# A change to a kernel

A Trainium2 kernel in Tile. Each change is traced through the code before it is run; then its result is given, and at the end why.

## The inputs

From the reference program:

~~~python
D_MODEL = 2048
BATCH = 1
SEQ = 256
DEPTH = 1
CHUNK = 64
N_HEADS_M = 4
HEAD_DIM_M = 256
D_M = N_HEADS_M * HEAD_DIM_M
N_HEADS_SB = 8
HEAD_DIM_SB = 128
D_SB = N_HEADS_SB * HEAD_DIM_SB
CONV_W = 4
D_FF = 5632
D_PLE = 256
Q_BLOCK = 128
ALPHA = (2.0 * DEPTH) ** 0.25
BETA = (8.0 * DEPTH) ** -0.25
LN_EPS = 1e-5
NEG_BIG = -1e30
F_BIAS_LO = 3.0
F_BIAS_HI = 6.0
IN_COLS = 4 * D_M + 2 * N_HEADS_M + 3 * D_SB + 2 * D_MODEL
kernel_name = "hybrid_mlstm_stickbreaking_macaron_deepnorm"
_drawn_inputs = setup_inputs
def setup_inputs(seed: int = 0) -> dict:
    key = jax.random.key(seed)
    ks = jax.random.split(key, 24)
    f32 = jnp.float32
    def nrm(k, shape, scale):
        return jax.random.normal(k, shape, f32) * scale
    col_scale = jnp.concatenate([
        jnp.ones((2 * D_M,), f32), jnp.full((D_M,), BETA, f32),
        jnp.ones((D_M + 2 * N_HEADS_M + 2 * D_SB,), f32), jnp.full((D_SB,), BETA, f32),
        jnp.ones((2 * D_MODEL,), f32)])
    f_bias = jnp.linspace(F_BIAS_LO, F_BIAS_HI, N_HEADS_M, dtype=f32)
    b_gates_m = jnp.concatenate([nrm(ks[5], (DEPTH, N_HEADS_M), 0.1),
                                 f_bias[None, :] + nrm(ks[6], (DEPTH, N_HEADS_M), 0.1)], axis=-1)
    return {
        "x": nrm(ks[0], (BATCH, SEQ, D_MODEL), 1.0),
        "p": nrm(ks[1], (DEPTH, BATCH, SEQ, D_PLE), 1.0),
        "ffn1_w1": nrm(ks[2], (DEPTH, D_MODEL, D_FF), D_MODEL ** -0.5),
        "ffn1_w3": nrm(ks[3], (DEPTH, D_MODEL, D_FF), D_MODEL ** -0.5),
        "ffn1_w2": nrm(ks[4], (DEPTH, D_FF, D_MODEL), BETA * D_FF ** -0.5),
        "ln1_g": 1.0 + nrm(ks[7], (DEPTH, D_MODEL), 0.02),
        "ln1_b": nrm(ks[8], (DEPTH, D_MODEL), 0.02),
        "w_in": nrm(ks[9], (DEPTH, D_MODEL, IN_COLS), D_MODEL ** -0.5) * col_scale,
        "b_gates_m": b_gates_m,
        "conv_m": nrm(ks[10], (DEPTH, CONV_W, 2 * D_M), CONV_W ** -0.5),
        "norm_m": 1.0 + nrm(ks[11], (DEPTH, D_M), 0.02),
        "w_up_m": nrm(ks[12], (DEPTH, D_M, D_MODEL), BETA * D_M ** -0.5),
        "w_up_sb": nrm(ks[13], (DEPTH, D_SB, D_MODEL), BETA * D_SB ** -0.5),
        "w_out": nrm(ks[14], (DEPTH, D_MODEL, D_MODEL), BETA * D_MODEL ** -0.5),
        "ln2_g": 1.0 + nrm(ks[15], (DEPTH, D_MODEL), 0.02),
        "ln2_b": nrm(ks[16], (DEPTH, D_MODEL), 0.02),
        "ffn2_w1": nrm(ks[17], (DEPTH, D_MODEL, D_FF), D_MODEL ** -0.5),
        "ffn2_w3": nrm(ks[18], (DEPTH, D_MODEL, D_FF), D_MODEL ** -0.5),
        "ffn2_w2": nrm(ks[19], (DEPTH, D_FF, D_MODEL), BETA * D_FF ** -0.5),
        "ln3_g": 1.0 + nrm(ks[20], (DEPTH, D_MODEL), 0.02),
        "ln3_b": nrm(ks[21], (DEPTH, D_MODEL), 0.02),
        "w_ple_gate": nrm(ks[22], (DEPTH, D_MODEL, D_MODEL), D_MODEL ** -0.5),
        "w_ple_proj": nrm(ks[23], (DEPTH, D_PLE, D_MODEL), D_PLE ** -0.5),
    }
def setup_inputs(seed=0):
    import zlib
    import numpy as np
    out = dict(_drawn_inputs(seed))
    spreads = {}
    factors = {'ln1_g': 3.088,
     'ln1_b': 2.885,
     'norm_m': 8.0,
     'ln2_g': 3.022,
     'ln2_b': 3.196,
     'ln3_g': 3.201,
     'ln3_b': 3.073}
    for name, (base, spread) in spreads.items():
        noise = np.random.default_rng([zlib.crc32(name.encode()), seed]).standard_normal(out[name].shape)
        drawn = base * np.exp(spread * noise) if base else spread * noise
        out[name] = jnp.asarray(drawn.astype(out[name].dtype))
    for name, factor in factors.items():
        out[name] = (out[name] * factor).astype(out[name].dtype)
    return out
~~~

## The kernel

This version passes the check below. Parts that the changes do not touch are left out, as marked.

~~~python
import heapq
from contextlib import ExitStack
import concourse.bass as bass
import concourse.tile as tile
from concourse import mybir
from concourse._compat import with_exitstack
F32 = mybir.dt.float32
F32R = mybir.dt.float32r
ACT = mybir.ActivationFunctionType
ALU = mybir.AluOpType
P = 128
S = 256
TT = S // P
D = 2048
FF = 5632
HM, DM = 4, 256
HS, DS = 8, 128
PLE = 256
ALPHA = 2.0 ** 0.25
EPS = 1e-5
COL = 512
PAGES = 51
TEMP_BUFS = 6
HELD = {"ffn": (11, 6), "mix": (6, 6), "woven": (9, 6), "wide": (11, 6)}
RAW_EDGE, SPLIT_EDGE = 4, 11
EDGE = 6
AHEAD = 3
PSUM_BUFS = 8
SKEW = 6
HEAD = 20
WARM = 5
WARM2 = 2
TURN_GAP = 3.4
BANK_GAP = 3.0
STICK_GAP = 12.0
GATED_GAP = 16.0
DELAY = {
    "alpha": 24.0, "away": 5.0, "sig": 5.0, "form": 18.0, "ln_turn": 3.6, "ln_step": 2.1, "gb": 14.0, "h": 8.0, "silu": 6.0, "late": 9.0, "last": 5.0, "rest": 1.2, "mt": 3.2,
    "sbt": 4.6, "g0": 3.0, "g1": 4.0, "g2": 12.0, "cv0": 1.0, "cv1": 5.0, "cv2": 1.3,
    "m0": 4.0, "m1": 4.0, "m2": 2.0, "m3": 4.6, "m4": 4.6, "sa": 1.4, "s0": 6.5, "s1a": 4.0, "s1": 4.5, "s2": 3.0, "s3": 5.0, "s4": 5.5,
}
class Sched:
    def __init__(self):
        self.now = 0.0
        self.heap = []
        self.count = 0
        self.slots = []
    def spawn(self, gen, delay=0.0):
        self.count += 1
        heapq.heappush(self.heap, (self.now + delay, self.count, gen))
    def slot(self, delay, gap):
        due = self.now + delay
        for t in sorted(self.slots):
            if abs(t - due) < gap - 1e-9:
                due = t + gap
        self.slots = [t for t in self.slots if t > self.now - gap] + [due]
        return due - self.now
    def spaced(self, gen, delay, gap):
        self.spawn(gen, self.slot(delay, gap))
    def step(self):
        due, _, gen = heapq.heappop(self.heap)
        try:
            delay = next(gen)
        except StopIteration:
            return
        self.count += 1
        heapq.heappush(self.heap, (max(due, self.now) + delay, self.count, gen))
    def run(self):
        while self.heap and self.heap[0][0] <= self.now + 1e-9:
            self.step()
    def until(self, ready):
        while not ready():
            assert self.heap, "nothing left to run"
            self.step()
class ActT:
    def __init__(self, alloc, forms=None, later=False):
        self.alloc, self.soon = alloc, forms is not None and not later
        self.forms, self.whole = forms, {}
        self.tiles = {}
        self.left = {}
    def get(self, c, tt):
        if (c, tt) not in self.tiles:
            self.tiles[c, tt] = self.alloc()
            self.left[c, tt] = 4
        return self.tiles[c, tt]
    def mark(self, c, tt, n):
        self.left[c, tt] -= n
    def ready(self, c, tt):
        return self.left.get((c, tt)) == 0
class Raw:
    def __init__(self, src, cols):
        self.src, self.cols, self.tile, self.early = src, cols, None, False
class Weight:
    def __init__(self, raw, loads, frees, make=None, after=None):
        self.raw, self.loads, self.frees, self.make, self.after = raw, loads, frees, make, after
        self.cols, self.uses, self.index, self.made, self.soon = raw.cols, 0, None, False, []
        self.by_load = False
class Unit:
    def __init__(self, tile, tt, acc, act, chunk, sub, start, stop, done):
        self.tile, self.cols, self.tt, self.acc = tile, tile.cols, tt, acc
        self.act, self.chunk, self.sub = act, chunk, sub
        self.start, self.stop, self.done, self.onto = start, stop, done, False
        tile.uses += 1
class Boundary:
    pass
class Mode:
    def __init__(self, name):
        self.name = name
def weave(main, side):
    n = sum(u.cols for u in main if isinstance(u, Unit))
    out, at, seen = [], 0, 0
    for u in main:
        out.append(u)
        if isinstance(u, Unit):
            seen += u.cols
            while at < len(side) and at * n < seen * len(side):
                out.append(side[at])
                at += 1
    return out
def flat(pairs):
    return [u for p in pairs for u in p]
def skewed(pairs):
    return [p[0] for p in pairs] + [p[1] for p in pairs]
@with_exitstack
def kernel_body(
    ctx: ExitStack,
    tc: tile.TileContext,
    x, p, ffn1_w1, ffn1_w3, ffn1_w2, ln1_g, ln1_b, w_in, b_gates_m, conv_m, norm_m,
    w_up_m, w_up_sb, w_out, ln2_g, ln2_b, ffn2_w1, ffn2_w3, ffn2_w2, ln3_g, ln3_b,
    w_ple_gate, w_ple_proj, out,
):
    nc = tc.nc
    x, out = x[0], out[0]
    p = p[0, 0]
    w_in, w_out, w_up_m, w_up_sb = w_in[0], w_out[0], w_up_m[0], w_up_sb[0]
    consts = ctx.enter_context(tc.tile_pool(name="consts", bufs=1))
    dram_pool = ctx.enter_context(tc.tile_pool(name="dram", bufs=1, space=bass.MemoryType.DRAM))
    page_pool = ctx.enter_context(tc.tile_pool(name="page", bufs=PAGES))
    temp_pool = ctx.enter_context(tc.tile_pool(name="temp", bufs=TEMP_BUFS))
    small = ctx.enter_context(tc.tile_pool(name="small", bufs=4))
    ps_pool = ctx.enter_context(tc.tile_pool(name="ps", bufs=PSUM_BUFS, space=bass.MemoryType.PSUM))
    ctx.enter_context(tc.manual_schedule())
    sched = Sched()
    temps = [0]
    def temp():
        sched.until(lambda: temps[0] < TEMP_BUFS)
        temps[0] += 1
        return temp_pool.tile([P, COL], F32, name="temp", tag="temp")
    def drop(n=1):
        temps[0] -= n
    def bank(delay):
        return sched.slot(delay, BANK_GAP)
    def misc(shape):
        return ps_pool.tile(shape, F32, name="ms", tag="ps")
    def big(shape=(P, 1024)):
        return page_pool.tile(list(shape), F32, name="big", tag="page")
    def act_tile():
        return page_pool.tile([P, 2, 4, P], F32R, name="actT", tag="page")
    tables = {ACT.Silu: "silu_and_others", ACT.Sigmoid: "sigmoid_and_others", ACT.Sqrt: "sqrt_and_others",
              ACT.Exp: "natural_log_exp_and_others", ACT.Ln: "natural_log_exp_and_others"}
    table = [None]
    def use_table(func):
        if func in tables and tables[func] != table[0]:
            table[0] = tables[func]
            nc.scalar.preload_act_table_set(table[0])
    def activate(out, in_, func, **kw):
        use_table(func)
        nc.scalar.activation(out, in_, func, **kw)
    ones = consts.tile([P, P], F32, name="ones")
    nc.vector.memset(ones[:], 1.0)
    ident = consts.tile([P, P], F32, name="ident")
    nc.gpsimd.affine_select(ident[:], ones[:], pattern=[[-1, P]], compare_op=ALU.is_equal,
                            fill=0.0, base=0, channel_multiplier=1)
    eps = consts.tile([P, 1], F32, name="eps")
    nc.vector.memset(eps[:], EPS)
    res = {(t, k): big() for t in range(TT) for k in range(2)}
    def xres(t, c0, n=COL):
        return res[t, c0 // 1024][:, c0 % 1024:c0 % 1024 + n]
    def load_x(c, t):
        nc.sync.dma_start(out=xres(t, c * COL), in_=x[t * P:(t + 1) * P, c * COL:(c + 1) * COL])
    away = dram_pool.tile([S, D], F32, name="away")
    def put_away(t, k):
        nc.sync.dma_start(out=away[t * P:(t + 1) * P, k * 1024:(k + 1) * 1024], in_=res.pop((t, k))[:])
        return
        yield
    def bring_back():
        for k in range(2):
            for t in range(TT):
                res[t, k] = big()
                nc.sync.dma_start(out=res[t, k][:], in_=away[t * P:(t + 1) * P, k * 1024:(k + 1) * 1024])
    tri = consts.tile([P, P], F32R, name="tri")
# ... lines 192 to 194 left out
    def make_tri():
        nc.scalar.copy(tri[:], lower)
        drop()
    bound = consts.tile([P, 1 + P], F32, name="bound")
    nc.vector.memset(bound[:], 3.0e38)
    nc.gpsimd.affine_select(bound[:], bound[:], pattern=[[1, 1 + P]], compare_op=ALU.is_ge,
                            fill=0.0, base=-1, channel_multiplier=-1)
    def split_psum(hi, lo, ps):
        nc.scalar.copy(hi, ps)
        nc.vector.tensor_tensor(out=lo, in0=ps, in1=hi, op=ALU.subtract)
    def transposed(src, act, c, t):
        ps = misc([P, 4, P])
        for k in range(4):
            nc.tensor.transpose(ps[:, k], src[:, k * P:(k + 1) * P], ident[:])
        dst = act.get(c, t)
        nc.scalar.copy(dst[:, 0], ps[:])
        if act.soon:
            if c not in act.whole:
                act.whole[c] = big()
            nc.scalar.copy(act.whole[c][:, t * COL:(t + 1) * COL], ps.rearrange("q k s -> q (k s)"))
        nc.vector.tensor_tensor(out=dst[:, 1], in0=ps[:], in1=dst[:, 0], op=ALU.subtract)
        act.mark(c, t, 4)
        if act.soon and all(act.ready(c, h) for h in range(TT)):
            sched.spawn(form_turn(act, c), DELAY["form"] + 5.0 * c)
    def form_turn(act, c):
        a = [act.whole[c][:, t * COL:(t + 1) * COL] for t in range(TT)]
        s12, s34 = temp(), temp()
        l, r = slice(0, 2 * P), slice(2 * P, 4 * P)
        nc.vector.tensor_tensor(out=s12[:, l], in0=a[1][:, r], in1=a[1][:, l], op=ALU.subtract)
        nc.vector.scalar_tensor_tensor(out=s12[:, r], in0=s12[:, l], scalar=-1.0, in1=a[0][:, l],
                                       op0=ALU.mult, op1=ALU.subtract)
        nc.vector.tensor_tensor(out=s34[:, l], in0=a[0][:, l], in1=a[1][:, l], op=ALU.subtract)
        nc.vector.tensor_tensor(out=s34[:, r], in0=a[0][:, r], in1=s12[:, r], op=ALU.add)
        yield 4.0
        for h, src in enumerate((s12, s34)):
            dst = act.forms.get(c, h)
            split_psum(dst[:, 0], dst[:, 1], src.rearrange("q (k s) -> q k s", s=P))
            drop()
            act.forms.mark(c, h, 4)
    def forms_later(act, c):
        act.whole[c] = big()
        for t in range(TT):
            hi, lo = (act.tiles[c, t][:, k].rearrange("q k s -> q (k s)") for k in range(2))
            nc.vector.tensor_tensor(out=act.whole[c][:, t * COL:(t + 1) * COL], in0=hi, in1=lo, op=ALU.add)
        yield 4.0
        yield from form_turn(act, c)
    def rows_of(w, r, col0, cols):
        ranges = col0 if isinstance(col0, list) else [(col0, cols)]
        return Raw([w[r:r + 2 * P, c:c + n].rearrange("(k p) c -> p k c", p=P) for c, n in ranges], cols)
    def plain(raw):
        return Weight(raw, [raw], [raw])
    def group(w, rows, col0, cols, act, done):
        accs = [{} for _ in range(TT)]
        pairs = []
        for i, r in enumerate(rows):
            tile = plain(rows_of(w, r, col0, cols))
            pairs.append([Unit(tile, t, accs[t], act, r // COL, r % COL // P,
                               i == 0, i == len(rows) - 1, done) for t in range(TT)])
        return pairs
    def seven(wa, ca, wb, cb, rows, cols, act, done, loaded):
        n = rows // (4 * P)
        accs = {m: {} for m in range(1, 8)}
        accs[2] = accs[1]
        def unit(m, i, tile, src, half, sub):
            return Unit(tile, half, accs[m], src, i, sub, i == 0 and m != 2, i == n - 1,
                        lambda ps, t, m=m: done(m, ps))
        def plus(out, a, b):
            def make():
                nc.vector.tensor_tensor(out=out.tile[:, :, :cols], in0=a.tile[:, :, :cols], in1=b.tile[:, :, :cols],
                                        op=ALU.add)
            return make
        def plus_load(out, src):
            def make():
                nc.gpsimd.dma_start(out=out.tile[:, :, :cols], in_=src, accum_op=ALU.add)
            return make
        one, rest, then = [], [], []
        for i in range(n):
            b11, b12, b22, b21 = (rows_of(w, (4 * i + sub) * P, c, cols)
                                  for w, c, sub in ((wa, ca, 0), (wb, cb, 0), (wb, cb, 2), (wa, ca, 2)))
            m1 = Weight(b11, [b11], [])
            if i in loaded[0]:
                m5 = Weight(b11, [], [], plus_load(b11, b12.src[0]), m1)
                m5.by_load = True
                m1.soon.append(m5)
            else:
                m5 = Weight(b11, [b12], [], plus(b11, b11, b12), m1)
            if i in loaded[1]:
                assert i in loaded[0]
                m7 = Weight(b12, [b12], [b12], plus_load(b12, b22.src[0]), m1)
                m7.by_load = b12.early = True
                (m6 if i else m1).soon.append(m7)
            else:
                m7 = Weight(b12, [b12, b22] if i in loaded[0] else [b22], [b12], plus(b12, b12, b22),
                            m1 if i in loaded[0] else m5)
            m6 = Weight(b11, [b22] if i in loaded[1] else [], [], plus(b11, b11, b22), m5)
            m2 = Weight(b21, [], [b21])
            m4 = Weight(b11, [b21], [b11], plus(b11, b11, b21), m6)
# ... lines 292 to 294 left out
            then += [unit(4, i, m4, act, 1, 2), unit(2, i, m2, act, 0, 2)]
            then[-1].onto = True
        first = []
        for i in range(n):
            first += one[i + 1:i + 2] + rest[i]
        return one[:1], first, then
    def in_line(pairs):
        out = []
        for head, first, then in pairs:
            at = max(len(out) - 4, 0)
            out = out[:at] + head + out[at:] + first + then
        return out
    def both7(w, ca, cb, act, dest, ready, loaded):
        r, held = {}, {}
        def put(k, t, a, b, op):
            nc.vector.tensor_tensor(out=r[k, t], in0=a, in1=b, op=op)
        def rest():
            u = r[0, 1]
            put(0, 1, held[7], u, ALU.add)
            z = r[1, 1] = dest(1, 1)
            nc.vector.scalar_tensor_tensor(out=z, in0=u, scalar=-1.0, in1=held[5],
                                           op0=ALU.mult, op1=ALU.subtract)
            ready(1, 1)
            return
            yield
        def done(m, ps):
            held[m] = ps
            if m == 1:
                r[0, 1] = dest(0, 1)
                nc.scalar.copy(r[0, 1], ps)
            elif m == 2:
                r[0, 0] = dest(0, 0)
                nc.scalar.copy(r[0, 0], ps)
                ready(0, 0)
            elif m == 6:
                r[1, 0] = dest(1, 0)
                put(0, 1, ps, r[0, 1], ALU.add)
                put(1, 0, held[5], r[0, 1], ALU.add)
                sched.spawn(rest(), DELAY["rest"])
            elif m == 4:
                sched.until(lambda: (1, 1) in r)
                put(0, 1, ps, r[0, 1], ALU.add)
                ready(0, 1)
            elif m == 3:
                put(1, 0, ps, r[1, 0], ALU.subtract)
                ready(1, 0)
        return seven(w, ca, w, cb, D, COL, act, done, loaded)
    program = []
    def mode(name):
        program.append(Mode(name))
    def boundary(name):
        program.append(Boundary())
        mode(name)
    class Norm:
        def __init__(self, g, b, act, scale, wait, away=None):
            self.g_in, self.b_in, self.act, self.scale, self.wait, self.away = g, b, act, scale, wait, away
            self.whole = set()
            self.stats, self.half = {}, {}
        def load(self):
# ... lines 354 to 362 left out
            def later():
                ps = misc([P, 32])
                nc.tensor.transpose(ps[:], raw[0:32, 0:P], ident[0:32, 0:32])
                self.gb = small.tile([P, 32], F32, name="gbT", tag="gbT", bufs=2)
                nc.vector.tensor_copy(out=self.gb[:], in_=ps[:])
                drop()
                return
                yield
            sched.spawn(later(), DELAY["gb"])
        def chunk(self, t, c):
            if t not in self.stats:
                self.stats[t] = small.tile([P, 4, 6], F32, name="stats", tag="stats", bufs=2)
            nc.vector.bn_stats(out=self.stats[t][:, c], in_=xres(t, c * COL))
            if c == 3:
                sched.spawn(self.finish(t))
        def finish(self, t):
            mv = small.tile([P, 2], F32, name="mv", tag="mv")
            nc.vector.bn_aggr(out=mv[:], in_=self.stats[t][:])
            rstd = small.tile([P, 1], F32, name="rstd", tag="rstd")
# ... lines 382 to 431 left out
    def scaled(xs):
        activate(xs, xs, ACT.Copy, scale=ALPHA)
        return
        yield
    def ffn(w1, w3, w2, act, norm, skew=True, ahead=()):
        n = FF // COL
        hT = ActT(act_tile)
        def turn(src, c, t):
            transposed(src, hT, c, t)
            drop()
            return
            yield
        def up(c):
            s = {}
            def gate(ps, t):
                s[t] = temp()
                activate(s[t][:], ps, ACT.Silu)
            def hidden(ps, t):
                nc.vector.tensor_tensor(out=s[t][:], in0=ps, in1=s[t][:], op=ALU.mult)
                sched.spaced(turn(s[t], c, t), DELAY["h"] + 2.0 * t, TURN_GAP)
            return group(w1, range(0, D, 2 * P), c * COL, COL, act, gate), group(w3, range(0, D, 2 * P), c * COL, COL, act, hidden)
        def up7(c):
            r, held = {}, {}
            def both(out, a, b, op):
                nc.vector.tensor_tensor(out=out, in0=a, in1=b, op=op)
            def done(m, ps):
                held[m] = ps
                if m == 1:
                    r["u"] = temp()
                    nc.scalar.copy(r["u"][:], ps)
                elif m == 2:
                    r["g0"] = temp()
                    activate(r["g0"][:], ps, ACT.Silu)
                    sched.spawn(late(r["u"], r["v"], r["z"], r["g0"]), DELAY["late" if c < n - 1 else "last"])
                elif m == 6:
                    u, v, z = r["u"], temp(), temp()
                    both(u[:], ps, u[:], ALU.add)
                    both(v[:], held[5], u[:], ALU.add)
                    r["v"], r["z"] = v, z
                    sched.spawn(rest(), DELAY["rest"])
                elif m == 4:
                    sched.until(lambda: "rest" in r)
                    both(r["u"][:], ps, r["u"][:], ALU.add)
                    sched.spawn(silu(r["u"]), DELAY["silu"])
                elif m == 3:
                    both(r["v"][:], ps, r["v"][:], ALU.subtract)
            def rest():
                both(r["u"][:], held[7], r["u"][:], ALU.add)
                both(r["z"][:], held[5], r["u"][:], ALU.add)
                r["rest"] = True
                return
                yield
            def silu(x):
                activate(x[:], x[:], ACT.Silu)
                return
                yield
            def late(u, v, z, g0):
                both(v[:], v[:], g0[:], ALU.mult)
                nc.vector.scalar_tensor_tensor(out=z[:], in0=z[:], scalar=-1.0, in1=u[:], op0=ALU.mult, op1=ALU.mult)
                drop(2)
                sched.spaced(turn(v, c, 0), DELAY["h"], TURN_GAP)
                sched.spaced(turn(z, c, 1), DELAY["h"] + 2.0, TURN_GAP)
                return
                yield
            return seven(w1, c * COL, w3, c * COL, D, COL, act, done, (range(c == 1, 4), range(c == 1, 4)))
        def down(*chunks):
            pairs = []
            for g in range(D // COL):
                def add(ps, t, g=g):
                    xs = xres(t, g * COL)
                    nc.vector.scalar_tensor_tensor(out=xs, in0=ps, scalar=0.5, in1=xs,
                                                   op0=ALU.mult, op1=ALU.add)
                    if n - 1 in chunks:
                        norm.chunk(t, g)
                pairs += group(w2, [c * COL + r for c in chunks for r in (0, 2 * P)], g * COL, COL, hT, add)
            return pairs
# ... lines 508 to 518 left out
    def start(c, t):
        xs = xres(t, c * COL)
        transposed(xs, xT, c, t)
        yield DELAY["alpha"]
        sched.spawn(scaled(xs))
    x1T = ActT(act_tile, ActT(act_tile), True)
    norm1 = Norm(ln1_g[0], ln1_b[0], x1T, None, (24.0, 3.0), put_away)
    ffn(ffn1_w1[0], ffn1_w3[0], ffn1_w2[0], xT, norm1, skew=False, ahead=[lambda: mixer_setup()])
    st = {}
    flags = set()
    def mixer_setup():
# ... lines 530 to 533 left out
        raw = temp()
        nc.sync.dma_start(out=raw[0:64, 0:P], in_=conv_m[0].rearrange("j (b q) -> (j b) q", q=P))
        nc.sync.dma_start(out=raw[64:72, 0:P], in_=norm_m[0].rearrange("(b q) -> b q", q=P))
        st["cw"] = small.tile([P, 72], F32, name="cw", bufs=1)
        st["bi"] = small.tile([HM, 1], F32, name="bi", bufs=1)
        st["bf"] = small.tile([HM, 1], F32, name="bf", bufs=1)
# ... lines 540 to 542 left out
        def later():
            yield DELAY["gb"]
            ps = misc([P, 72])
            nc.tensor.transpose(ps[:], raw[0:72, 0:P], ident[0:72, 0:72])
            nc.vector.tensor_copy(out=st["cw"][:], in_=ps[:])
            drop()
            flags.add("cw")
        sched.spawn(later())
    def wait(*names):
        while not all(f in flags for f in names):
            yield 0.6
    sq0 = 2 * DM * HM + 2 * DM * HM + 2 * HM
    def sb_columns(ps, t, heads):
        n = len(heads) * DS
        stage = temp()
        nc.scalar.copy(stage[:, :n], ps[:, :n])
        sched.spaced(sb_turn(t, stage, heads), DELAY["sbt"], BANK_GAP)
    def sv_dest(k, t):
        if ("sv", t) not in st:
            st["sv", t] = big()
        return st["sv", t][:, k * COL:(k + 1) * COL]
    def sv_ready(k, t):
        flags.update(("sv", t, 4 * k + h) for h in range(4))
    def sb_turn(t, stage, heads):
        ps = misc([P, 4, P])
# ... lines 568 to 579 left out
    def gates_done(ps, t):
        stage_g[t] = small.tile([P, 2 * HM], F32, name="gst", tag="gst", bufs=2)
        nc.scalar.copy(stage_g[t][:], ps[:, 0:2 * HM])
        sb_columns(ps[:, 2 * HM:], t, (0, 1))
        if t == TT - 1:
            sched.spawn(gates(), DELAY["g0"])
    def gates():
        ps = misc([HM, 2, S])
# ... lines 588 to 609 left out
        ps = misc([P, 2, TT, HM])
        for k, src in enumerate((ig, sp)):
            for t in range(TT):
                nc.tensor.transpose(ps[:, k, t], src[:, t * P:(t + 1) * P], ident[0:HM, 0:HM])
        st["a"] = small.tile([P, TT, HM], F32, name="aT", bufs=1)
        st["em"] = small.tile([P, TT, HM], F32, name="em", bufs=1)
# ... lines 616 to 619 left out
    def qk_done(which, g):
        stage = {}
        def done(ps, t):
            stage[t] = temp()
            nc.scalar.copy(stage[t][:], ps)
            if t == TT - 1:
                sched.spawn(conv(which, g, stage), DELAY["cv0"])
        return done
    def conv(which, g, stage):
        yield from wait("cw")
        for e in range(2):
# ... lines 631 to 636 left out
            if ("qk", h) not in st:
                st["qk", h] = page_pool.tile([P, 2, 2, S], F32, name="qk", tag="page")
            acc = temp().rearrange("q (k s) -> q k s", s=S)
            def w(j, k):
                b = j * 16 + 8 * which + 2 * h + k
                return st["cw"][:, b:b + 1]
# ... lines 643 to 655 left out
    def v_done(g):
        def done(ps, t):
            st["v", t, g] = big()[:, 0:2 * (DM + 1)].rearrange("q (h d) -> q h d", d=DM + 1)
            nc.scalar.copy(st["v", t, g][:, :, DM:], ones[:, 0:2].rearrange("q (h d) -> q h d", d=1))
            nc.scalar.copy(st["v", t, g][:, :, 0:DM], ps.rearrange("q (h d) -> q h d", d=DM))
            flags.add(("v", t, g))
        return done
    def mo_dest(k, t):
        if ("mo", t) not in st:
            st["mo", t] = big()
        return st["mo", t][:, k * COL:(k + 1) * COL]
    def sigmoids(parts):
        for a, flag in parts:
            activate(a, a, ACT.Sigmoid)
            flags.add(flag)
        return
        yield
    def in_two(tile, flag):
        have = []
        def ready(k, t):
            have.append((tile(t)[:, k * COL:(k + 1) * COL], flag(k, t)))
            if len(have) % 2 == 0:
                sched.spawn(sigmoids(have[-2:]), DELAY["sig"])
        return ready
    mo_ready = in_two(lambda t: st["mo", t], lambda k, t: ("mo", t, k))
    ymT, ysbT = ActT(act_tile), ActT(act_tile)
    def diag(tl):
        return tl[:, 0:512].rearrange("q (a s) -> q a s", s=S)[:, :, 0:P]
    def causal(tl, strict):
        b = bound[:, 1 - strict:1 - strict + P].rearrange("q (a s) -> q a s", a=1).broadcast_to([P, 2, P])
        nc.vector.tensor_tensor(out=diag(tl), in0=diag(tl), in1=b, op=ALU.min)
    ym_away = dram_pool.tile([2 * TT * P, 2 * 4 * P], F32, name="ymaway")
    def ym_rows(c, t):
        r = (c * TT + t) * P
        return ym_away[r:r + P, :].rearrange("p (k a q) -> p k a q", k=2, a=4)
    def put_ym_away(c, t):
        nc.sync.dma_start(out=ym_rows(c, t), in_=ymT.tiles.pop((c, t))[:].bitcast(F32))
        return
        yield
    def bring_ym_back(units):
        def one(c, t):
            ymT.tiles[c, t] = act_tile()
            nc.sync.dma_start(out=ymT.tiles[c, t][:].bitcast(F32), in_=ym_rows(c, t))
        out = []
        for i in range(0, len(units), 4):
            out += [lambda i=i: one(i // 8, i // 4 % 2)] + units[i:i + 4] if i < 16 else units[i:i + 4]
        return out
    def mlstm(h):
# ... lines 704 to 706 left out
        ps = misc([P, S])
# ... lines 708 to 714 left out
        ps = misc([P, 3 * P])
# ... lines 716 to 722 left out
        mv = small.tile([P, TT, 2], F32, name="hmv", tag="hmv")
        r = small.tile([P, TT], F32, name="hr", tag="hr")
        den = small.tile([P, TT], F32, name="den", tag="den", bufs=2)
# ... lines 726 to 745 left out
        for t in range(TT):
            stats = small.tile([P, 6], F32, name="hst", tag="hst")
            nc.vector.bn_stats(out=stats[:], in_=hs[:, t])
            nc.vector.bn_aggr(out=mv[:, t], in_=stats[:])
        rstd = small.tile([P, TT, 1], F32, name="hrs", tag="hrs")
# ... lines 751 to 767 left out
        ps = misc([P, TT, 2, P])
# ... lines 769 to 775 left out
        for _, src, y, g in parts:
            activate(y, src, ACT.Copy, scale=g)
        for d, _, y, _ in parts:
# ... lines 779 to 790 left out
        ps = misc([P, 3 * P])
# ... lines 792 to 805 left out
        hi, lo = (halves[:, k].rearrange("q a s -> q (a s)") for k in range(2))
# ... lines 807 to 809 left out
        ps = misc([P, 3 * P])
# ... lines 811 to 820 left out
        ps = misc([P, S])
# ... lines 822 to 825 left out
        for dst, src in parts:
            nc.scalar.copy(dst[:, 0], src)
        for dst, src in parts:
# ... lines 829 to 832 left out
    def in_sequence(gens):
        for g in gens:
            yield from g
# ... lines 836 to 843 left out
    def v(g):
        return flat(group(w_in, range(0, D, 2 * P), 2048 + g * COL, COL, x1T, v_done(g)))
    def sb(*heads):
        col0 = [(sq0 + h * DS, 2 * DS) for h in heads[::2]]
        return flat(group(w_in, range(0, D, 2 * P), col0, len(heads) * DS, x1T,
                          lambda ps, t: sb_columns(ps, t, heads)))
    heads = iter(range(HS))
    def lane():
        for h in heads:
            yield from stick(h)
# ... lines 854 to 856 left out
    def gate_done(g, half):
        def done(ps, t):
            if (g, t) not in gt:
                gt[g, t] = big()
            activate(gt[g, t][:, half * COL:(half + 1) * COL], ps, ACT.Sigmoid)
            flags.add(("gate", g, t, half))
        return done
    def merged(g, t):
        return gt[g // 2 * 2, t][:, g % 2 * COL:(g % 2 + 1) * COL]
    def up_done(g, half, last):
        def done(ps, t):
            sched.until(lambda: ("gate", g, t, half) in flags)
            a = gt[g, t][:, half * COL:(half + 1) * COL]
            nc.vector.tensor_tensor(out=a, in0=ps, in1=a, op=ALU.mult)
            if last:
                nc.vector.tensor_tensor(out=merged(g, t), in0=gt[g, t][:, 0:COL], in1=gt[g, t][:, COL:], op=ALU.add)
                if g == 3:
                    sched.spawn(merge_turn(g, t), DELAY["mt"])
        return done
    def merge_turn(g, t):
        transposed(merged(g, t), mergedT, g, t)
        return
        yield
    def branch(g, half):
        return flat(group(w_in, range(0, D, 2 * P), ga0 + half * D + g * COL, COL, x1T, gate_done(g, half)))
    def ups(g, swap=False):
        parts = [flat(group(w_up_m, range(0, HM * DM, 2 * P), g * COL, COL, ymT, up_done(g, 0, swap))),
                 flat(group(w_up_sb, range(0, HS * DS, 2 * P), g * COL, COL, ysbT, up_done(g, 1, not swap)))]
        if swap:
            parts.reverse()
        return parts[0] + parts[1]
    every = (range(4), range(4))
    def gate_dest(g):
        def dest(k, t):
            if (g, t) not in gt:
                gt[g, t] = big()
            return gt[g, t][:, k * COL:(k + 1) * COL]
        return dest
    later = (range(1, 4), range(1, 4))
    def pair(g):
        return both7(w_in, ga0 + g * COL, ga0 + D + g * COL, x1T, gate_dest(g), in_two(lambda t: gt[g, t], lambda k, t: ("gate", g, t, k)), every)
    program.append(lambda: [sched.spawn(lane()) for _ in range(2)])
    program.append(lambda: sched.spawn(in_sequence([gated(h) for h in range(HM)])))
    gate = branch(0, 1)
    main = v(0) + v(1) + sb(8, 9, 2, 3) + sb(10, 11, 4, 5) + [Mode("wide")] + sb(12, 13, 6, 7) + sb(14, 15) + [lambda: sched.spawn(lane())] + branch(0, 0) + gate[:4] + bring_ym_back(gate[4:] + ups(0)) + ups(1) + ups(2)
    mode("woven")
    program.extend(weave(main, in_line([both7(w_in, sq0 + 2 * HS * DS, sq0 + 2 * HS * DS + COL, x1T, sv_dest, sv_ready, later),
                                   both7(w_in, 3072, 3072 + COL, x1T, mo_dest, mo_ready, every), pair(1), pair(2), pair(3)])))
    mode("mix")
    program.append(bring_back)
    program.append(lambda: [sched.spawn(merge_turn(g, t), 1.0 + 2.0 * g + t) for g in range(3) for t in range(TT)])
# ... lines 908 to 910 left out
    def out_done(g):
        def done(ps, t):
            assert (t, g) in norm1.whole
            xs = xres(t, g * COL)
            nc.vector.scalar_tensor_tensor(out=xs, in0=xs, scalar=ALPHA, in1=ps, op0=ALU.mult, op1=ALU.add)
            norm2.chunk(t, g)
        return done
    for g in range(4):
        pairs = group(w_out, range(0, D, 2 * P), g * COL, COL, mergedT, out_done(g))
        if g == 3:
            program.extend(flat(pairs[:-SKEW]) + skewed(pairs[-SKEW:]))
        else:
            program.extend(flat(pairs))
        if g == 1:
            program.append(norm2.load)
    boundary("ffn")
    x3T = ActT(act_tile)
    norm3 = Norm(ln3_g[0], ln3_b[0], x3T, None, (16.0, 4.0))
    ffn(ffn2_w1[0], ffn2_w3[0], ffn2_w2[0], x2T, norm3)
    pT = ActT(act_tile)
    proj = {}
    def load_p():
        for t in range(TT):
            raw = temp()
            nc.sync.dma_start(out=raw[:, 0:PLE], in_=p[t * P:(t + 1) * P])
            sched.spawn(turn_p(raw, t), 8.0)
    def turn_p(raw, t):
        ps = misc([P, 2, P])
        for k in range(2):
            nc.tensor.transpose(ps[:, k], raw[:, k * P:(k + 1) * P], ident[:])
        dst = pT.get(0, t)
        split_psum(dst[:, 0, 0:2], dst[:, 1, 0:2], ps[:])
        pT.mark(0, t, 4)
        drop()
        return
        yield
    def proj_done(g):
        def done(ps, t):
            if (g // 2, t) not in proj:
                proj[g // 2, t] = big()
            nc.scalar.copy(proj[g // 2, t][:, (g % 2) * COL:(g % 2 + 1) * COL], ps)
        return done
    def ple_done(g, n):
        def done(ps, t):
            sched.until(lambda: (t, g) in norm3.whole)
            ys = [temp()[:, :n] for _ in range(COL // n)]
            for k, y in enumerate(ys):
                activate(y, ps[:, k * n:(k + 1) * n], ACT.Sigmoid)
            for k, y in enumerate(ys):
                c0 = g * COL + k * n
                nc.vector.tensor_tensor(out=y, in0=y, in1=proj[c0 // 1024, t][:, c0 % 1024:c0 % 1024 + n], op=ALU.mult)
                nc.vector.tensor_tensor(out=y, in0=y, in1=xres(t, c0, n), op=ALU.add)
                nc.sync.dma_start(out=out[t * P:(t + 1) * P, c0:c0 + n], in_=y)
                drop()
        return done
    at = len(program) - 24
    program.insert(at, load_p)
    for g in range(4):
        program.extend(flat(group(w_ple_proj[0], range(0, PLE, 2 * P), g * COL, COL, pT, proj_done(g))))
    for g, n in enumerate((COL, COL, COL, COL // 2)):
        pairs = group(w_ple_gate[0], range(0, D, 2 * P), g * COL, COL, x3T, ple_done(g, n))
        program.extend(flat(pairs) if n == COL else flat(pairs[:-2]) + skewed(pairs[-2:]))
    def warm(n):
        ps = misc([P, P])
        for _ in range(n):
            nc.tensor.matmul(ps[:], ones[:], ones[:], start=True, stop=True)
    warm(WARM)
    weights, edges, modes = [], [], [(0, "ffn")]
    for u in program:
        if isinstance(u, Boundary):
            edges.append(len(weights))
        elif isinstance(u, Mode):
            modes.append((len(weights), u.name))
        elif isinstance(u, Unit) and u.tile.index is None:
            u.tile.index = len(weights)
            weights.append(u.tile)
    raws = []
    for r in (r for w in weights for r in w.loads):
        raws.insert(len(raws) - (AHEAD if r.early else 0), r)
    splits = {}
    pos = {"load": 0, "split": 0, "at": 0, "raw": 0}
    def at_edge(j):
        return any(-EDGE <= j - e < EDGE for e in edges)
    def limits(j):
        if at_edge(j):
            return RAW_EDGE, SPLIT_EDGE
        return HELD[[m for e, m in modes if e <= j][-1]]
    def pieces(j):
        return [slice(0, 1), slice(1, 2)] if j == 0 else [slice(0, 2)]
    def loads(most=len(raws)):
        while pos["load"] < most and pos["raw"] < (4 if pos["at"] < 6 else limits(pos["split"])[0]):
            j = pos["load"]
            r = raws[j]
            r.tile = page_pool.tile([P, 2, COL], F32, name="raw", tag="page")
            for ks in pieces(j):
                at = 0
                for src in r.src:
                    n = src.shape[-1]
                    nc.sync.dma_start(out=r.tile[:, ks, at:at + n], in_=src[:, ks])
                    at += n
                if j == 0 and ks.start == 0:
                    load_x(0, 1)
            pos["load"] += 1
            pos["raw"] += 1
    def make(j):
        if j >= len(weights):
            return
        w = weights[j]
        if w.after is not None and w.after.index >= pos["split"]:
            return
        if w.make and not w.made and not w.by_load and all(r.tile is not None for r in w.loads):
            w.make()
            w.made = True
    def split_one():
        j = pos["split"]
        w = weights[j]
        make(j)
        assert w.made or not w.make
        r = w.raw.tile[:, :, :w.cols]
        splits[j] = [page_pool.tile([P, 2, COL], F32R, name="split", tag="page") for _ in range(2)]
        hi, lo = (h[:, :, :w.cols] for h in splits[j])
        for ks in pieces(j):
            nc.scalar.copy(hi[:, ks], r[:, ks])
            make(j + 1)
            if weights[min(j + 1, len(weights) - 1)].made or not weights[min(j + 1, len(weights) - 1)].make:
                make(j + 2)
            nc.vector.tensor_tensor(out=lo[:, ks], in0=r[:, ks], in1=hi[:, ks], op=ALU.subtract)
        pos["split"] += 1
        for f in w.soon:
            assert f.raw.tile is not None
            f.make()
            f.made = True
        pos["raw"] -= len(w.frees)
        for r in w.frees:
            r.tile = None
        loads()
    def splits_due():
        most = pos["at"] + 3 if pos["at"] < 8 else len(weights)
        while pos["split"] < most and len(splits) < limits(pos["split"])[1]:
            split_one()
            if at_edge(pos["split"]):
                break
    for c in range(4):
        if c == 0:
            load_x(0, 0)
            loads(1)
        for t in range(TT):
            if c:
                load_x(c, t)
            sched.spawn(start(c, t), max(0.01 * t, 5.2 * c + 1.3 * t - 2.6))
        loads(2 * c + 2)
    sched.run()
    split_one()
    sched.now = 0.02
    sched.run()
    splits_due()
    warm(WARM2)
    make_tri()
    for u in program:
        if isinstance(u, (Boundary, Mode)):
            continue
        if not isinstance(u, Unit):
            u()
            continue
        sched.until(lambda: u.act.ready(u.chunk, u.tt))
        j = u.tile.index
        pos["at"] = max(pos["at"], j)
        while pos["split"] <= j:
            split_one()
        if u.start:
            u.acc["ps"] = ps_pool.tile([P, COL], F32, name="mm", tag="ps")
        ps = u.acc["ps"][:, :u.cols]
        a, w = u.act.tiles[u.chunk, u.tt], splits[j]
        for k in range(2):
            hi, lo = a[:, 0, u.sub + k], a[:, 1, u.sub + k]
            first, last = u.start and k == 0, u.stop and k == 1
            nc.tensor.matmul(ps, hi, w[0][:, k, :u.cols], start=first, stop=False, skip_group_check=u.onto)
            nc.tensor.matmul(ps, hi, w[1][:, k, :u.cols], start=False, stop=False, skip_group_check=u.onto)
            nc.tensor.matmul(ps, lo, w[0][:, k, :u.cols], start=False, stop=last, skip_group_check=u.onto)
        sched.now += 6 * 0.2161 * u.cols / COL
        u.tile.uses -= 1
        if u.tile.uses == 0:
            splits.pop(j)
        if u.stop:
            u.done(ps, u.tt)
        sched.run()
        splits_due()
    assert not sched.heap and not temps[0]
_INS = ["x", "p", "ffn1_w1", "ffn1_w3", "ffn1_w2", "ln1_g", "ln1_b", "w_in", "b_gates_m", "conv_m", "norm_m",
        "w_up_m", "w_up_sb", "w_out", "ln2_g", "ln2_b", "ffn2_w1", "ffn2_w3", "ffn2_w2", "ln3_g", "ln3_b",
        "w_ple_gate", "w_ple_proj"]
_OUTS = [((1, S, D), "float32")]
def kernel(**inputs):
    import numpy as np
    import concourse.bacc as bacc
    from concourse.bass_utils import run_bass_kernel_spmd
    nc = bacc.Bacc("TRN2", target_bir_lowering=False, num_devices=1, dynamic_dma_scratch_size=4096)
    arrays, args = {}, []
    for name in _INS:
        a = np.ascontiguousarray(inputs[name])
        arrays[f"in_{name}_dram"] = a
        args.append(nc.dram_tensor(f"in_{name}_dram", a.shape, mybir.dt.from_np(a.dtype), kind="ExternalInput").ap())
    for i, (shape, dtype) in enumerate(_OUTS):
        dt = mybir.dt.from_np(np.dtype(dtype))
        args.append(nc.dram_tensor(f"out_{i}_dram", shape, dt, kind="ExternalOutput").ap())
    with tile.TileContext(nc) as tc:
        kernel_body(tc, *args)
    r = run_bass_kernel_spmd(nc, [arrays], core_ids=[0])
    return r.results[0]["out_0_dram"]
~~~

## The check

Each version is built for the chip and then run in the instruction-level simulator with its race detector on. The run must end, and the outputs must be finite and agree with the reference within bounds. A version can fail by a data race, a semaphore race, a deadlock, NaN or inf, wrong values, a read of memory that it has not written, or a refusal by the build. The simulator fills memory that was never written with NaN and refuses most reads of bytes that still belong to an earlier tile. Tile gives a tile its slot at its first write; tiles of one tag take their slots in the order in which the code first writes them, while other ready work may be reordered; a deadlock over slots is found when the kernel is built.

## Change 1, to the kernel above

~~~diff
--- before.py
+++ after.py
@@ -19,9 +19,11 @@
 ALPHA = 2.0 ** 0.25
 EPS = 1e-5
 COL = 512
-PAGES = 51
+RAWS = 9
+SPLITS = 12
+PAGES = 51 - RAWS - SPLITS
 TEMP_BUFS = 6
-HELD = {"ffn": (11, 6), "mix": (6, 6), "woven": (9, 6), "wide": (11, 6)}
+HELD = {"ffn": (11, 6), "mix": (6, 6), "woven": (9, 6), "wide": (9, 6)}
 RAW_EDGE, SPLIT_EDGE = 4, 11
 EDGE = 6
 AHEAD = 3
@@ -87,9 +89,24 @@
         self.left[c, tt] -= n
     def ready(self, c, tt):
         return self.left.get((c, tt)) == 0
+class Region:
+    def __init__(self, tile):
+        self.tile, self.free = tile, list(range(tile.shape[1]))
+    def take(self, n, like=None):
+        at = [self.free.pop(0) for _ in range(n)]
+        if like:
+            at.sort(reverse=like[0] > like[1])
+        return at
+    def give(self, pages):
+        self.free += [p for p in pages if p is not None]
+    def sheet(self, n):
+        return self.tile[:, n].rearrange("q (a b) -> q a b", a=2)
+    def both(self, at):
+        a, b = sorted(at)
+        return self.tile[:, a:b + 1:b - a]
 class Raw:
     def __init__(self, src, cols):
-        self.src, self.cols, self.tile, self.early = src, cols, None, False
+        self.src, self.cols, self.tile, self.page, self.early = src, cols, None, None, False
 class Weight:
     def __init__(self, raw, loads, frees, make=None, after=None):
         self.raw, self.loads, self.frees, self.make, self.after = raw, loads, frees, make, after
@@ -139,6 +156,8 @@
     temp_pool = ctx.enter_context(tc.tile_pool(name="temp", bufs=TEMP_BUFS))
     small = ctx.enter_context(tc.tile_pool(name="small", bufs=4))
     ps_pool = ctx.enter_context(tc.tile_pool(name="ps", bufs=PSUM_BUFS, space=bass.MemoryType.PSUM))
+    raw_pages = Region(consts.tile([P, RAWS, 2 * COL], F32, name="raws"))
+    split_pages = Region(consts.tile([P, SPLITS, 2 * COL], F32R, name="splits"))
     ctx.enter_context(tc.manual_schedule())
     sched = Sched()
     temps = [0]
@@ -1001,7 +1020,11 @@
         while pos["load"] < most and pos["raw"] < (4 if pos["at"] < 6 else limits(pos["split"])[0]):
             j = pos["load"]
             r = raws[j]
-            r.tile = page_pool.tile([P, 2, COL], F32, name="raw", tag="page")
+            if raw_pages.free:
+                r.page, = raw_pages.take(1)
+                r.tile = raw_pages.sheet(r.page)
+            else:
+                r.tile = page_pool.tile([P, 2, COL], F32, name="raw", tag="page")
             for ks in pieces(j):
                 at = 0
                 for src in r.src:
@@ -1021,33 +1044,78 @@
         if w.make and not w.made and not w.by_load and all(r.tile is not None for r in w.loads):
             w.make()
             w.made = True
+    held = {}
+    def through(j):
+        w = weights[j]
+        for f in w.soon:
+            assert f.raw.tile is not None
+            f.make()
+            f.made = True
+        pos["raw"] -= len(w.frees)
+        for r in w.frees:
+            raw_pages.give([r.page])
+            r.tile = r.page = None
+    def whole(j):
+        w = weights[min(j, len(weights) - 1)]
+        return w.made or not w.make
+    def ahead(j):
+        make(j)
+        if whole(j):
+            make(j + 1)
     def split_one():
         j = pos["split"]
         w = weights[j]
         make(j)
         assert w.made or not w.make
         r = w.raw.tile[:, :, :w.cols]
-        splits[j] = [page_pool.tile([P, 2, COL], F32R, name="split", tag="page") for _ in range(2)]
+        if len(split_pages.free) > 1:
+            held[j] = split_pages.take(2)
+            splits[j] = [split_pages.sheet(n) for n in held[j]]
+        else:
+            splits[j] = [page_pool.tile([P, 2, COL], F32R, name="split", tag="page") for _ in range(2)]
         hi, lo = (h[:, :, :w.cols] for h in splits[j])
         for ks in pieces(j):
             nc.scalar.copy(hi[:, ks], r[:, ks])
-            make(j + 1)
-            if weights[min(j + 1, len(weights) - 1)].made or not weights[min(j + 1, len(weights) - 1)].make:
-                make(j + 2)
+            ahead(j + 1)
             nc.vector.tensor_tensor(out=lo[:, ks], in0=r[:, ks], in1=hi[:, ks], op=ALU.subtract)
         pos["split"] += 1
-        for f in w.soon:
-            assert f.raw.tile is not None
-            f.make()
-            f.made = True
-        pos["raw"] -= len(w.frees)
-        for r in w.frees:
-            r.tile = None
+        through(j)
+        loads()
+    def two(j):
+        if j == 0 or j + 1 >= len(weights) or at_edge(j) or at_edge(j + 1):
+            return False
+        a, b = weights[j:j + 2]
+        if min(a.cols, b.cols) < COL or None in (a.raw.page, b.raw.page) or a.raw is b.raw:
+            return False
+        ahead(j)
+        return whole(j) and whole(j + 1)
+    def split_two():
+        j = pos["split"]
+        at = [w.raw.page for w in weights[j:j + 2]]
+        his, los = split_pages.take(2, at), split_pages.take(2, at)
+        r, hi, lo = raw_pages.both(at), split_pages.both(his), split_pages.both(los)
+        nc.scalar.copy(hi, r)
+        ahead(j + 2)
+        nc.vector.tensor_tensor(out=lo, in0=r, in1=hi, op=ALU.subtract)
+        for k in range(2):
+            held[j + k] = [his[k], los[k]]
+            splits[j + k] = [split_pages.sheet(n) for n in held[j + k]]
+        pos["split"] += 2
+        for k in range(2):
+            through(j + k)
         loads()
     def splits_due():
         most = pos["at"] + 3 if pos["at"] < 8 else len(weights)
-        while pos["split"] < most and len(splits) < limits(pos["split"])[1]:
-            split_one()
+        while pos["split"] < most:
+            room = limits(pos["split"])[1] - len(splits)
+            if pos["split"] + 1 < most and two(pos["split"]):
+                if room < 2 or len(split_pages.free) < 4:
+                    break
+                split_two()
+            elif room < 1:
+                break
+            else:
+                split_one()
             if at_edge(pos["split"]):
                 break
     for c in range(4):
@@ -1091,6 +1159,7 @@
         u.tile.uses -= 1
         if u.tile.uses == 0:
             splits.pop(j)
+            split_pages.give(held.pop(j, []))
         if u.stop:
             u.done(ps, u.tt)
         sched.run()
~~~

### Trace

1. The hunks in order.
- Constants: `RAWS = 9`, `SPLITS = 12`, `PAGES` 51 → 30 (tag "page"); the raw limit of mode "wide" 11 → 9.
- `Region`: a free list over dim 1 of one tile; `sheet` views one page, `both` views two by a stepped slice. `Raw` gains `page`.
- Two tiles in `consts`: "raws" [128, 9, 1024] F32, "splits" [128, 12, 1024] F32R.
- `loads`: raw weights go to a region page, else to tag "page".
- `through`, `whole`, `ahead` factored out; `split_one` takes region pages; new `two`, `split_two`; `splits_due` tries pairs.
- Main loop: split pages are given back when `uses == 0`.

2. SBUF space. Each page is 1024 × 4 = 4096 bytes per partition. Before: 51 × 4096 = 208896. After: (30 + 9 + 12) × 4096 = 208896. The total is unchanged.

3. Operands. `both([5,2])` sorts to a=2, b=5, slice `2:6:3`, pages 2 and 5, shape [128, 2, 1024], step 3072 elements. The largest step is 11 × 1024 = 11264 for splits and 8192 for raws. The Trainium skill, "SBUF — State Buffer", puts the failure of the step field at 32768 elements, and these steps stay inside the row of 12288 or 9216 elements. Engines and dtypes equal those of `split_one`: ScalarE copy F32 → F32R, VectorE subtract. `a == b` cannot arise, since `a.raw is b.raw` returns False and live pages are distinct.

4. Pairing. Does weight j get its own halves? Take `at = [5, 2]`, free splits [7, 3, 0, 9]. `his` pops 7, 3 and sorts descending, since `like[0] > like[1]`: [7, 3]. `los` is [9, 0]. The instructions map sorted to sorted: raw 2 → hi 3, lo 0; raw 5 → hi 7, lo 9. `held[j] = [7, 9]` belongs to raw 5, the page of j. With `at = [2, 5]` the sort is ascending and the map holds too. Full pages are read only if `min(a.cols, b.cols) >= COL`, so all 1024 columns were loaded.

5. In-place sums of `seven`. Can `two` make a sum too early or pair a stale page? `make` returns while `w.after.index >= pos["split"]`, so `plus(b11, b11, b12)` is traced only after m1's split is traced. A `by_load` weight becomes `whole` only in `through` of its owner; if the owner is j and the weight j+1, `whole(j + 1)` is False and the pair is refused. In `split_two`, `ahead(j + 2)` runs with `pos["split"]` still j, between the copy and the subtract; a weight whose `after` is j or j+1 is held back by that line. A weight sharing raw b11 further down the chain has an `after` not yet split, which holds it too. m2 frees b21 and follows m4, which reads b21, in `then`; `whole(m4)` puts the sum before `through(m2)`. Lines 292 to 294 of `seven`, with part of the order, are left out.

6. Reuse of region pages. `raw_pages.give([r.page])` comes after the traced subtract; `split_pages.give(held.pop(j, []))` comes after the last matmul of that weight. A later write to the page is a later write to the same tile, and Tile tracks write-after-read from the access history. No semaphore is written by hand. The accumulating `nc.gpsimd.dma_start(..., accum_op=ALU.add)` is traced in `through`, for `m5` after both readers of the page. Each page is loaded before its split, as the weight's `loads` precede it.

7. Supply of loads. Does `split_one` meet `w.raw.tile is None`? Start: `loads(1)`, `loads(2)`, then 4, limited by `pos["raw"] < 4` while `at < 6`. `split_one` at j=0 frees page 0 if the weight is plain, and `loads()` refills to 4. `two(1)` pairs 1 and 2 when `1 + 1 < most = 3`. Pairs refuse unloaded raws by `None in (...)`, and each split ends in `loads()`. A refused pair falls to `split_one`, with the same demand as before. The lowered "wide" limit of 9 equals the "woven" limit that already serves the same mix of weights.

8. Progress of `splits_due`. When `two` is True and `room < 2` or fewer than 4 pages are free, the loop breaks. The main loop still forces `while pos["split"] <= j: split_one()`. So the lookahead is shorter, never stuck. Outside edges `len(splits) <= 6` from `splits_due`, 12 pages, which the region holds.

9. Slots of tag "page", the main suspicion. The region's 21 pages are no longer lent to activations. Does demand exceed 30?
- Edges: raw limit 4, split limit 11, so 22 split pages, 12 in the region and up to 10 from the pool. Before: others + 4 + 22 ≤ 51 allowed others up to 25. After: others + 10 ≤ 30 needs others ≤ 20 if all 11 are reached. At an edge the loop splits one weight per unit (`if at_edge(pos["split"]): break`) while one retires every two units, and the edge spans 12 indices: from 6 held, about 12 splits against 6 retired, so 11 is roughly reachable.
- Edge after `w_out`, from the printed lines: `res` 4, `mergedT` 8, `x2T` up to 8, forms up to 8 and `whole` up to 4 that arrive as `mergedT` retires. With split pages at their peak while the next activations are awaited, the printed lines give 4 + 8 + 8 + 10 = 30, or 4 + 8 + 8 + 4 with the pool splits draining once units resume.
- "ffn": raw limit 11, 2 from the pool. Others: 4 + 8 + 8, plus `hT` tiles between `up7` and `down`. Before: others ≤ 51 − 11 − 12 = 28; after: others + 2 ≤ 30, the same 28.
- "woven" and "wide": 9 + 12 in the region, others ≤ 30. Before woven allowed 30, wide 28.
- "mix": before others ≤ 51 − 6 − 12 = 33; after ≤ 30. At `bring_back`: `res` 4, `gt` up to 8, `mergedT` 8, `x1T` 8 if still read, 28 in all; the forms have retired. The first "mix" stretch is in left-out lines.
A raw or split from the pool waits for a slot rather than failing, and deadlock needs a release that lies behind the waiter. The counts reach 30 but no printed line shows 31. The edge counts rest on lines of `ffn`, `finish` and `turn` that are left out.

10. A leftover: pool pages taken at an edge are released after their last matmul, and `held.pop(j, [])` returns nothing for them, so the free list gains no false page. `give` drops `None` for pool raws. The new `held` in `kernel_body` is shadowed by the local `held` in `both7` and `up7`.

11. Weighing. No fault is certain. The possible one is a slot deadlock on tag "page" at an edge or in "mix", where the margin fell by 5 and 3 pages; the printed counts touch 30 without passing it. The riskiest new access is the paired write `nc.scalar.copy(hi, r)` over stepped pages, closed by `at.sort(reverse=like[0] > like[1])`. The version should pass, with deadlock at build as the next most likely outcome.

Verdict before the run: it passes the check (chance of passing: 66 in 100).

### Result

The version passed the check.

## Why change 1 passed

A near version deadlocked:

~~~text
DeadlockException: Deadlock detected!
Tile big_7192 (needed by I-7193, InstTensorCopy from kernel.py::593) is waiting for a slot of tag 'page' of pool 'page' (bufs=29); all of that tag's slots are held by actT_4632, actT_4660, actT_4697, actT_4716, actT_4735, actT_4760, actT_4786, actT_4805, actT_5339, actT_5342, actT_5443, actT_5446, actT_5536, actT_5539, actT_5654, actT_5657, actT_6895, actT_6896, actT_6997, actT_7000, actT_7173, big_5806, big_5957, big_6273, big_6445, big_6622, big_6818, big_7171, raw_6926.
[cut]
~~~

From that version to this one:

~~~diff
--- before.py
+++ after.py
@@ -20,9 +20,9 @@
 EPS = 1e-5
 COL = 512
-RAWS = 10
+RAWS = 9
 SPLITS = 12
 PAGES = 51 - RAWS - SPLITS
 TEMP_BUFS = 6
-HELD = {"ffn": (11, 6), "mix": (6, 6), "woven": (9, 6), "wide": (11, 6)}
+HELD = {"ffn": (11, 6), "mix": (6, 6), "woven": (9, 6), "wide": (9, 6)}
 RAW_EDGE, SPLIT_EDGE = 4, 11
 EDGE = 6
~~~

The tightest resource is tag "page". The message gives the deciding rule: a tile waits for a slot, and the build reports a deadlock if no holder can release first. The code decides who competes for slots. `loads` falls back to `page_pool.tile(..., name="raw", tag="page")` once `raw_pages.free` is empty, which happens when a mode's raw limit exceeds `RAWS`.

The near version had `RAWS = 10`, so 51 − 10 − 12 = 29 slots, and a "wide" limit of 11, one above the region. The message lists 21 `actT`, 7 `big` and `raw_6926`, 29 holders, with `big_7192` waiting: 30 wanted. The phase is likely "wide". Only "ffn" and "wide" had a limit above 10, and the "ffn" entry is the same in both versions.

This version has `RAWS = 9`, giving 30 slots, and `"wide": (9, 6)`, which keeps that mode's raw loads inside the region. The same 28 activation holders plus the waiter need 29 of 30. Either edit alone was not run.

The kernel before the change had `"wide": (11, 6)` too. It was protected by one pool of 51, where any raw or split page not in use served activations. In the regions, idle pages are not lent. A run on the chip is not shown.

The trace in hindsight. One count in step 9 is incomplete: its "mix" list at `bring_back` leaves out `ymT` and `ysbT`, four tiles each, which `ups(3)` still reads; the only place left for that call is lines 908 to 910, after `bring_back`. Step 9 decided it, through '"woven" and "wide": 9 + 12 in the region, others ≤ 30'. Its figure "wide 28" is the room left with 11 raws and 12 split pages all held, not a bound on demand: the near message shows 29 activation tiles wanted. Step 11 placed the slot doubt at the edges and in "mix", while the near deadlock likely arose in "wide". The edge and "mix" counts of step 9 and the order in step 5 rested on left-out lines. The pass settles, for the build and the simulator, the slot doubts, the pairing in step 4 and the page reuse in step 6.

To carry over. When pages are carved out of a shared pool into fixed regions with a fallback to the pool, compare each mode's holding limit with its region size. Then add any spill to that mode's other live tiles and set the sum against the reduced `bufs`.
